# Last layer's split down projection: operand ring of three slots, fold order on the vector engine, and the reordered normalise-and-store tail

A Trainium2 kernel in raw Bass, reviewed for correctness before it was run.

## The reference

~~~python
import jax, jax.numpy as jnp
from jax import lax
import numpy as np
D_MODEL = 1024
BATCH = 1
SEQ = 512
DEPTH = 2
CHUNK = 64
HEAD_DIM = 64
ROPE_THETA = 10000.0
RMS_EPS = 1e-6
A_Q_HEADS = 8
A_KV_HEADS = 2
A_WINDOW = 128
A_WINDOW_CHUNKS = A_WINDOW // CHUNK
B_HEADS = 4
B_LEFT_CHUNKS = 8
REL_CLIP = 128
C_HEADS = 4
C_BLOCK = 128
D_FF = 2816
CONV_WIDTH = 3
A_Q = A_Q_HEADS * HEAD_DIM
A_KV = A_KV_HEADS * HEAD_DIM
B_HD = B_HEADS * HEAD_DIM
C_HD = C_HEADS * HEAD_DIM
IN_SPLITS = [A_Q, A_KV, A_KV, B_HD, B_HD, B_HD, C_HD, C_HD, C_HD, C_HEADS]
N_IN = sum(IN_SPLITS)
N_BRANCH = 3
kernel_name = "hybrid_gated_swa_chunkrel_fox_convglu"
def rmsnorm(x, g):
    xf = x.astype(jnp.float32)
    y = xf * lax.rsqrt(jnp.mean(xf * xf, axis=-1, keepdims=True) + RMS_EPS)
    return (y * g.astype(jnp.float32)).astype(x.dtype)
def rope(t, pos):
    d = t.shape[-1]
    inv = ROPE_THETA ** (-jnp.arange(0, d, 2, dtype=jnp.float32) / d)
    ang = pos[:, None] * inv[None, :]
    cos, sin = jnp.cos(ang)[:, None, :], jnp.sin(ang)[:, None, :]
    tf = t.astype(jnp.float32)
    t1, t2 = tf[..., : d // 2], tf[..., d // 2:]
    return jnp.concatenate([t1 * cos - t2 * sin, t2 * cos + t1 * sin], axis=-1).astype(t.dtype)
def chunk_band(t, n_prev):
    b, s, h, d = t.shape
    nc = s // CHUNK
    tc = t.reshape(b, nc, CHUNK, h, d)
    tp = jnp.pad(tc, ((0, 0), (n_prev, 0), (0, 0), (0, 0), (0, 0)))
    return jnp.concatenate([tp[:, j:j + nc] for j in range(n_prev + 1)], axis=2)
def band_valid(nc, n_prev):
    c = jnp.arange(nc)[:, None]
    kk = jnp.arange((n_prev + 1) * CHUNK)[None, :]
    return (c - n_prev + kk // CHUNK) >= 0
def swa_sink_attention(q, k, v, sinks):
    b, s, hq, d = q.shape
    nc = s // CHUNK
    g = hq // A_KV_HEADS
    n_prev = A_WINDOW_CHUNKS - 1
    qc = q.reshape(b, nc, CHUNK, A_KV_HEADS, g, d)
    kb, vb = chunk_band(k, n_prev), chunk_band(v, n_prev)
    logits = jnp.einsum('bnqhgd,bnkhd->bnhgqk', qc, kb).astype(jnp.float32) * (d ** -0.5)
    valid = band_valid(nc, n_prev)
    logits = jnp.where(valid[None, :, None, None, None, :], logits, -jnp.inf)
    sink = jnp.broadcast_to(sinks.astype(jnp.float32).reshape(1, 1, A_KV_HEADS, g, 1, 1),
                            logits.shape[:-1] + (1,))
    probs = jax.nn.softmax(jnp.concatenate([logits, sink], axis=-1), axis=-1)[..., :-1]
    out = jnp.einsum('bnhgqk,bnkhd->bnqhgd', probs.astype(v.dtype), vb)
    return out.reshape(b, s, hq * d)
def chunk_relpos_attention(q, k, v, rel_table):
    b, s, h, d = q.shape
    nc = s // CHUNK
    n_prev = B_LEFT_CHUNKS
    kw = (n_prev + 1) * CHUNK
    qc = q.reshape(b, nc, CHUNK, h, d)
    kb, vb = chunk_band(k, n_prev), chunk_band(v, n_prev)
    logits = jnp.einsum('bnqhd,bnkhd->bnhqk', qc, kb).astype(jnp.float32) * (d ** -0.5)
    rel = jnp.arange(CHUNK)[:, None] + n_prev * CHUNK - jnp.arange(kw)[None, :]
    idx = jnp.clip(rel, -REL_CLIP, REL_CLIP) + REL_CLIP
    bias = rel_table.astype(jnp.float32)[:, idx]
    logits = logits + bias[None, None]
    valid = band_valid(nc, n_prev)
    logits = jnp.where(valid[None, :, None, None, :], logits, -jnp.inf)
    probs = jax.nn.softmax(logits, axis=-1)
    out = jnp.einsum('bnhqk,bnkhd->bnqhd', probs.astype(v.dtype), vb)
    return out.reshape(b, s, h * d)
def forgetting_attention(q, k, v, log_f):
    b, s, h, d = q.shape
    nb = s // C_BLOCK
    F = jnp.cumsum(log_f, axis=1)
    Fk = F.transpose(0, 2, 1)
    qb = q.reshape(b, nb, C_BLOCK, h, d).transpose(1, 0, 2, 3, 4)
    Fqb = F.reshape(b, nb, C_BLOCK, h).transpose(1, 0, 3, 2)
    starts = jnp.arange(nb) * C_BLOCK
    key_pos = jnp.arange(s)
    def block(args):
        q_blk, Fq, t0 = args
        logits = jnp.einsum('bqhd,bshd->bhqs', q_blk, k).astype(jnp.float32) * (d ** -0.5)
        logits = logits + Fq[..., None] - Fk[:, :, None, :]
        qpos = t0 + jnp.arange(C_BLOCK)
        logits = jnp.where(key_pos[None, :] <= qpos[:, None], logits, -jnp.inf)
        p = jax.nn.softmax(logits, axis=-1)
        return jnp.einsum('bhqs,bshd->bqhd', p.astype(v.dtype), v)
    out = lax.map(block, (qb, Fqb, starts))
    return out.transpose(1, 0, 2, 3, 4).reshape(b, s, h * d)
def hybrid_mixer(xn, w_in, b_f, sinks, rel_table, w_gate, b_gate, w_br_a, w_br_b, w_br_c, w_out):
    b, s, _ = xn.shape
    u = xn @ w_in
    offs = [int(o) for o in np.cumsum(IN_SPLITS)[:-1]]
    qa, ka, va, qb, kb, vb, qc, kc, vc, fc = jnp.split(u, offs, axis=-1)
    pos = jnp.arange(s, dtype=jnp.float32)
    hd = HEAD_DIM
    qa = rope(qa.reshape(b, s, A_Q_HEADS, hd), pos)
    ka = rope(ka.reshape(b, s, A_KV_HEADS, hd), pos)
    ya = swa_sink_attention(qa, ka, va.reshape(b, s, A_KV_HEADS, hd), sinks)
    yb = chunk_relpos_attention(qb.reshape(b, s, B_HEADS, hd), kb.reshape(b, s, B_HEADS, hd),
                                vb.reshape(b, s, B_HEADS, hd), rel_table)
    log_f = jax.nn.log_sigmoid((fc + b_f).astype(jnp.float32))
    yc = forgetting_attention(qc.reshape(b, s, C_HEADS, hd), kc.reshape(b, s, C_HEADS, hd),
                              vc.reshape(b, s, C_HEADS, hd), log_f)
    gates = jax.nn.sigmoid(xn @ w_gate + b_gate).reshape(b, s, N_BRANCH, D_MODEL)
    merged = (gates[:, :, 0] * (ya @ w_br_a) + gates[:, :, 1] * (yb @ w_br_b)
              + gates[:, :, 2] * (yc @ w_br_c))
    return merged @ w_out
def conv_glu_ffn(xn, w_up, conv_w, conv_b, w_down):
    h = xn @ w_up
    s = h.shape[1]
    hp = jnp.pad(h, ((0, 0), (CONV_WIDTH - 1, 0), (0, 0)))
    hc = conv_b
    for j in range(CONV_WIDTH):
        hc = hc + hp[:, j:j + s] * conv_w[j]
    gate, up = jnp.split(hc, 2, axis=-1)
    return (jax.nn.silu(gate) * up) @ w_down
def setup_inputs(seed: int = 0) -> dict:
    key = jax.random.key(seed)
    ks = jax.random.split(key, 20)
    f32 = jnp.float32
    def nrm(k, shape, scale):
        return jax.random.normal(k, shape, f32) * scale
    L = DEPTH
    return {
        "x": nrm(ks[0], (BATCH, SEQ, D_MODEL), 1.0),
        "norm1_g": 1.0 + nrm(ks[1], (L, D_MODEL), 0.02),
        "w_in": nrm(ks[2], (L, D_MODEL, N_IN), D_MODEL ** -0.5),
        "b_f": 3.0 + nrm(ks[3], (L, C_HEADS), 0.5),
        "sinks": nrm(ks[4], (L, A_Q_HEADS), 0.5),
        "rel_bias": nrm(ks[5], (L, B_HEADS, 2 * REL_CLIP + 1), 0.1),
        "w_gate": nrm(ks[6], (L, D_MODEL, N_BRANCH * D_MODEL), D_MODEL ** -0.5),
        "b_gate": nrm(ks[7], (L, N_BRANCH * D_MODEL), 0.02),
        "w_br_a": nrm(ks[8], (L, A_Q, D_MODEL), A_Q ** -0.5),
        "w_br_b": nrm(ks[9], (L, B_HD, D_MODEL), B_HD ** -0.5),
        "w_br_c": nrm(ks[10], (L, C_HD, D_MODEL), C_HD ** -0.5),
        "w_out": nrm(ks[11], (L, D_MODEL, D_MODEL), D_MODEL ** -0.5),
        "norm2_g": 1.0 + nrm(ks[12], (L, D_MODEL), 0.02),
        "w_up": nrm(ks[13], (L, D_MODEL, 2 * D_FF), D_MODEL ** -0.5),
        "conv_w": nrm(ks[14], (L, CONV_WIDTH, 2 * D_FF), CONV_WIDTH ** -0.5),
        "conv_b": nrm(ks[15], (L, 2 * D_FF), 0.02),
        "w_down": nrm(ks[16], (L, D_FF, D_MODEL), D_FF ** -0.5),
        "final_g": 1.0 + nrm(ks[17], (D_MODEL,), 0.02),
    }
def reference(x, norm1_g, w_in, b_f, sinks, rel_bias, w_gate, b_gate, w_br_a, w_br_b, w_br_c,
              w_out, norm2_g, w_up, conv_w, conv_b, w_down, final_g):
    h = x
    for l in range(DEPTH):
        h = h + hybrid_mixer(rmsnorm(h, norm1_g[l]), w_in[l], b_f[l], sinks[l], rel_bias[l],
                             w_gate[l], b_gate[l], w_br_a[l], w_br_b[l], w_br_c[l], w_out[l])
        h = h + conv_glu_ffn(rmsnorm(h, norm2_g[l]), w_up[l], conv_w[l], conv_b[l], w_down[l])
    return rmsnorm(h, final_g)
_drawn_inputs = setup_inputs
def setup_inputs(seed=0):
    import zlib
    import numpy as np
    out = dict(_drawn_inputs(seed))
    spreads = {}
    factors = {'norm1_g': 5.404,
     'sinks': 8.0,
     'rel_bias': 6.722,
     'b_gate': 8.0,
     'norm2_g': 2.786,
     'final_g': 2.873}
    for name, (base, spread) in spreads.items():
        noise = np.random.default_rng([zlib.crc32(name.encode()), seed]).standard_normal(out[name].shape)
        drawn = base * np.exp(spread * noise) if base else spread * noise
        out[name] = __import__('jax').numpy.asarray(drawn.astype(out[name].dtype))
    for name, factor in factors.items():
        out[name] = (out[name] * factor).astype(out[name].dtype)
    return out
~~~

## The kernel before

This version passed the check below.

Parts that the change does not touch are left out, as marked.

~~~python
from contextlib import ExitStack
import concourse.bass as bass
import numpy as np
from concourse import mybir
F32 = mybir.dt.float32
F32R = mybir.dt.float32r
ACT = mybir.ActivationFunctionType
ALU = mybir.AluOpType
P = 128
L = 2
S = 512
D = 1024
C = D // P
T = S // P
HD = 64
Q_SCALE = HD ** -0.5
EPS = 1e-6
A_PAIRS, B_PAIRS, C_PAIRS = 4, 2, 2
PAIRS = A_PAIRS + B_PAIRS + C_PAIRS
REL_CLIP = 128
D_FF = 2816
FF = D_FF // P
HALVES = (12, 10)
KP = FF // 2
STAGE_UNIT = 55
FIRST_PASS, SECOND_PASS = ("p1", "p5", "p6", "p4"), ("p7", "p2", "p3")
FIRST_ENDS = ("p1", "p6", "p5", "p4")
NEG = -1e30
LOWEST = -3e38
WARM = 19
RAW = 4
SPL = 2
SLOT = 8 * P
WIN = [("win", i) for i in range(10)] + [("vg", j) for j in range(C // 2)] + [("win", i) for i in range(10, 14)]
GATES = [u for b in range(3) for p in range(C // 2)
         for u in (("gate", b, 2 * p), ("gate", b, 2 * p + 1), ("proj", b, p))]
WOUT = [("wout", m) for m in range(C)]
MIX = WIN + GATES + WOUT
NMIX = len(MIX)
NUP = 2 * FF
NDOWN = 2 * 2 * C
UNITS = NMIX + NUP + NDOWN
PROJ_K = (A_PAIRS, B_PAIRS, C_PAIRS)
PROJ_K0 = (0, A_PAIRS, A_PAIRS + B_PAIRS)
Q_WIN = {0: 0, 1: 1, 2: 2, 3: 3, 6: 4, 7: 5, 10: 6, 11: 7}
K_WIN = {4: 0, 8: 1, 9: 2, 12: 3, 13: 4}
V_WIN = {5: 0}
ROPE = [0, 1, 2, 3, 4]
V_AT = {7: 0}
RT_COLS_AT = 8
AUG_AT = 15
F_ROW = (64, 0, 96, 32)
REL_AT = 14
F_AT = (3, 2)
MEAN_AT = (1, 0)
CHUNK = 64
CHUNKS = S // CHUNK
A_STEPS = [(g, c) for g in range(A_PAIRS // 2) for c in range(CHUNKS)]
NA = len(A_STEPS)
STEPS = A_STEPS + [(p, t, s) for p in range(A_PAIRS, PAIRS) for t in range(T) for s in range(2)]
NSTEP = len(STEPS)
GROUPS = NSTEP // 8
TURN, PV = 3, 4
NPROB = TURN + 1
SPLIT_QK = [[("qa", 0, 0, 0), ("qa", 1, 0, 0), ("ka", 0, 0, 0), ("ka", 0, 1, 0)], [("qa", 2, 0, 0), ("qa", 3, 0, 0)]]
SPLIT_QK += [[("q", p, s, s) for s in range(2)] + [("k", p - 3, s, to) for s in range(2) for to in (s, 1 - s)]
             for p in range(A_PAIRS, PAIRS)]
QK_AT = [sum(len(x) for x in SPLIT_QK[:p]) for p in range(GROUPS + 1)]
QK_UNIT = 6
BURSTS = [4 * b + 3 for b in range(NA // 4)] + [NA + 8 * b + 7 for b in range(B_PAIRS + C_PAIRS)]
# ... lines 71 to 93 left out
    return ahead, inside, g
AHEAD, INSIDE, GMIX = groups_of_mixer()
NBANK = 4
assert GMIX % NBANK == 0 and NMIX % SPL == 0 and NUP % RAW == 0 and NDOWN % RAW == 0
Q_A11, Q_S2, Q_A12, Q_A22 = range(4)
H2 = S // 2
LAST_W = {"p1": 0, "p5": S, "p6": 2 * S, "p4": 3 * S, "p2": 0, "p3": S, "p7": 2 * S}
LAST_X = {"p1": 0, "p6": H2, "p5": 2 * H2, "p4": 3 * H2, "p2": 0, "p7": H2, "p3": 2 * H2}
SPLITS_1 = ("w01", "x01", "x2", "w23", "x3")
SPLITS_2 = ("w2", "x01", "w01", "x2")
NEEDS = {"p1": "x01", "p5": "x2", "p6": "w23", "p4": "x3", "p7": "x01", "p2": "w01", "p3": "x2"}
def slot_of(q):
    return q - (2 * KP - 4) if q >= 2 * KP - 2 else q % 2
def splits_of(q):
    return SPLITS_1 if q < KP else SPLITS_2
def split_at(q, what):
    before = min(q, KP) * len(SPLITS_1) + max(0, q - KP) * len(SPLITS_2)
    return before + splits_of(q).index(what) + 1
def order_of(q):
    return SECOND_PASS if q >= KP else FIRST_ENDS if q == KP - 1 else FIRST_PASS
def product_at(q, x):
    before = min(q, KP) * len(FIRST_PASS) + max(0, q - KP) * len(SECOND_PASS)
    return before + order_of(q).index(x) + 1
FOLDS = [(x, t) for x in ("u", "v") for t in range(2)]
LATE_FOLDS = [("v22", t) for t in range(2)]
END_FOLDS = [(x, t) for t in range(2) for x in ("c21", "c22")]
FOLD_AT = {x: i + 1 for i, x in enumerate(FOLDS + LATE_FOLDS + END_FOLDS)}
COPIES = [(x, t) for x in ("w", "u", "v", "c21") for t in range(2)]
COPY_AT = {x: i + 1 for i, x in enumerate(COPIES)}
TILE_AT = {(x, t): 2 * i + t + 1 for i, x in enumerate(("p7", "p2", "p3")) for t in range(2)}
LAST_ORDER = (2, 3, 0, 1)
def const_array():
    i, j = np.arange(P)[:, None], np.arange(2 * P)[None, :]
    chunk = S // 8
    parts = {}
    parts["ident"] = np.eye(P)
    parts["mean"] = np.full((P, P), 1.0 / D)
    parts["mask_b"] = np.where(j[:, :P] // chunk <= i // chunk, 0.0, NEG)
    parts["mask_c"] = np.concatenate([np.zeros((P, S - P)), np.where(j[:, :P] <= i, 0.0, NEG)], 1)
    frow = np.zeros((P, 5))
    for f in range(4):
        for part in range(2):
            frow[F_ROW[f] + 2 + part, f] = -1.0
            frow[F_ROW[f] + part, 4] = 1.0
# ... lines 138 to 141 left out
CONST_AT, CONST_COLS = {}, 0
# ... lines 143 to 146 left out
def rotary_table():
    inv = np.float32(10000.0) ** (-np.arange(0, HD, 2, dtype=np.float32) / np.float32(HD))
    ang = np.arange(S, dtype=np.float32)[None, :] * inv.astype(np.float32)[:, None]
    rows = np.tile(ang, (P // (HD // 2), 1)).astype(np.float64)
# ... lines 151 to 162 left out
TURNED = max(turned_at(i) + width(i) for i in range(NSTEP))
# ... lines 164 to 167 left out
RAW_PER_LAYER = [sum(1 for n in range(UNITS) if raw_slot(n) == s) for s in range(RAW)]
RAW_AT_FFN = [sum(1 for n in range(NMIX) if raw_slot(n) == s) for s in range(RAW)]
# ... lines 170 to 174 left out
def build(nc, A):
    with ExitStack() as ctx:
        def sb(name, shape, dt=F32):
            return ctx.enter_context(nc.sbuf_tensor(name, shape, dt))
        def under(name, shape, dt):
            with nc.sbuf_tensor(name, shape, dt) as t:
                return t
        def ps(name):
            return ctx.enter_context(nc.psum_tensor(name, [P, S], F32))
        def sem(name):
            return ctx.enter_context(nc.semaphore(name))
# ... lines 186 to 250 left out
        MERGED_AT = [0, 1, 2, 3, 4, 5, 8, 9]
# ... lines 252 to 263 left out
        HP = S + 2
        pads = q[:, :, :].rearrange("p c s -> p (c s)")[:, 0:4 * HP].rearrange("p (i s) -> p i s", i=4)
        hpad = [[pads[:, 2 * i + j, :] for j in range(2)] for i in range(2)]
        cv = [[k[:, 2 * i + j, :] for j in range(2)] for i in range(2)]
        th = [v[:, j].rearrange("p t d -> p (t d)") for j in range(2)]
        x_raw = act2_f[:, 0:FF * S].rearrange("p (c s) -> p c s", s=S)
        x_four = act2_f[:, 0:FF * S].rearrange("p (k i n) -> p k i n", i=4, n=H2)
        s1_all = s1_f[:, :].rearrange("p (k n) -> p k n", n=H2)
        hg_flat = hg[:, :, :, :].rearrange("p i c s -> p (i c s)")
        raw_flat = raw[:, :, :].rearrange("p r n -> p (r n)")
        w_ops = [[whi[:, :, :].rearrange("p s n -> p (s n)"), wlo[:, :, :].rearrange("p s n -> p (s n)")],
                 [hg_flat[:, 0:4 * S], hg_flat[:, 4 * S:8 * S]]]
        x_ops = [[probT_r[:, 0:2 * S], probT_r[:, 2 * S:4 * S]], [hg_flat[:, 8 * S:10 * S], hg_flat[:, 10 * S:12 * S]]]
        end_ops = act2[:, :, :, :].rearrange("p j c s -> p (j c s)")
        for at in (0, 9 * S):
            w_ops += [[end_ops[:, at:at + 3 * S], end_ops[:, at + 3 * S:at + 6 * S]]]
            x_ops += [[end_ops[:, at + 6 * S:at + 6 * S + 3 * H2], end_ops[:, at + 6 * S + 3 * H2:at + 9 * S]]]
        raw_last = [raw_flat[:, 0:4 * S], raw_flat[:, 4 * S:8 * S], hg_f[:, 12 * S:16 * S]]
        def x_quarter(p, i, n=1):
            return x_four[:, dsl(p, 1), i:i + n, :].rearrange("p k i n -> p (k i n)")
        def s1_of(p):
            if isinstance(p, int) and p == KP - 1:
                return act2_f[:, FF * S:FF * S + H2]
            return s1_all[:, dsl(p, 1), :].rearrange("p k n -> p (k n)")
        staged = [s1_f[:, :], probT[:, :, :].rearrange("p i n -> p (i n)")]
        w_sum, v_sum = [k[:, t, :] for t in range(2)], [k[:, 2 + t, :] for t in range(2)]
        u_sum = [v[:, t].rearrange("p t d -> p (t d)") for t in range(2)]
        bank = [ps(f"dense{i}") for i in range(NBANK)]
        bank_s = [ps("scores0"), ps("scores1")]
# ... lines 293 to 295 left out
        junk_r = tmp[1][:, :]
        bank_of = {"p1": bank_s, "p5": [bank_t, bank_y], "p6": bank[0:2], "p4": bank[2:4],
                   "p2": bank_s, "p3": [bank_t, bank_y], "p7": bank[0:2]}
        for t in range(2):
            y_left[t] = bank_of["p2"][t][:, :]
            y_right[t] = bank_of["p3"][t][:, :]
        raw_in = [sem(f"raw_in{i}") for i in range(RAW)]
# ... lines 303 to 415 left out
        stored = sem("stored")
        past_wait = {e: sem(f"past_wait_{e}") for e in ("sp", "dve", "pool", "act")}
        def wait_alone(eng, name, sem_, value):
            eng.wait_ge(sem_, value)
# ... lines 420 to 470 left out
        def _(sp):
# ... lines 472 to 536 left out
            def load_down_last(l):
                for q_ in range(2 * KP):
# ... lines 539 to 542 left out
                    else:
                        sp.wait_ge(last_l, split_at(q_ - 3, "w23" if q_ - 3 < KP else "w01"))
                    to = raw_last[q_ % 3]
                    p = q_ % KP
# ... lines 547 to 553 left out
                    if q_ == KP:
                        sp.dma_start(gain_row, A["gain_row"]).then_inc(gain_row_in, 16)
            for l in range(L):
                for n in range(NMIX):
# ... lines 558 to 572 left out
                for half in range(1 if l == L - 1 else 2):
                    for j in range(2):
                        load_up_pair(l, half, j, j)
                    with sp.Fori(1, KP if l == L - 1 else HALVES[half] // 2) as it:
                        for jj in range(2):
                            load_up_pair(l, half, it * 2 + jj, jj)
                    if l == L - 1:
                        load_down_last(l)
                    else:
                        load_down(l, half)
                if l + 1 < L:
                    load_next_first(l)
            for i, t in enumerate(LAST_ORDER):
                for half in range(1 if i == T - 1 else 0, 2):
                    sp.wait_ge(o_fin_v if half else o_fin_p, i + 1)
                    sp.dma_start(A["out"][0, t * P:(t + 1) * P, half * S:(half + 1) * S],
                                 out_st[:, t, half * S:(half + 1) * S]).then_inc(stored, 16)
            sp.wait_ge(stored, 2 * T * 16)
        @block.tensor
        def _(pe):
            mm = nc.tensor.matmul
            pe.sem_inc(used.sem, used.head)
            pe.sem_inc(turned.sem, turned.head)
            pe.sem_inc(pv.sem, pv.head)
            pe.sem_inc(scores.sem, scores.head)
            pe.sem_inc(v_turn.sem, v_turn.head)
            def split_mm(out, col, s, xhi, xlo, start, stop, m=P):
                a, b = whi[:, s, col:col + m], wlo[:, s, col:col + m]
                mm(out, a, xhi, start=start, stop=False)
# ... lines 602 to 842 left out
            def down_last(l):
# ... lines 844 to 847 left out
                for q_ in range(2 * KP - 3):
                    for x in order_of(q_):
                        pe.wait_ge(last_l, split_at(q_, NEEDS[x]))
                        if q_ == 0 and x in ("p6", "p4"):
                            pe.wait_ge(hp.sem, hp.at(l, NUP - 3 if x == "p6" else NUP - 1))
                        if q_ == 0 and x == "p4":
                            pe.wait_ge(fin_diff, 3)
                            turn_residual(bank_of["p4"], 0, 2)
                        for t in range(2):
                            if q_ == KP and x == "p3":
                                pe.wait_ge(fold, FOLD_AT[("v", t)])
                            elif q_ == KP:
                                pe.wait_ge(copied, COPY_AT[("u" if x == "p7" else "w", t)])
                            last = tile(q_, x, t, (q_, x) == (0, "p6"), q_ == KP - 1)
                            if q_ == KP - 1 and t == 0:
                                last.then_inc(tile_a, 1)
                        last.then_inc(last_p, 1)
                ends = (2 * KP - 3, 2 * KP - 2, 2 * KP - 1)
                for x in SECOND_PASS:
                    for t in range(2):
                        for q_ in ends:
                            pe.wait_ge(last_l, split_at(q_, NEEDS[x]))
                            last = tile(q_, x, t, False, q_ == ends[2])
                        last.then_inc(tile_b, 1)
# ... lines 872 to 895 left out
        def _(act):
# ... lines 897 to 899 left out
            def split_hi(l, n, s, r, arrived, cols):
                act.wait_ge(raw_in[r], arrived)
                act.wait_ge(used.sem, used.at(l, n - SPL))
                fn(whi[:, s, 0:cols], raw[:, r, 0:cols], ACT.Copy).then_inc(w_hi.sem, 1)
            def split_hi_mixer(l, n):
                split_hi(l, n, n % SPL, raw_slot(n), raw_value(l, n), unit_cols(MIX[n]))
            def split_hi_ffn(l, f, r, cols):
                split_hi(l, NMIX + f, r % SPL, r, raw_value_ffn(l, f, r), cols)
            def gained_hi(m, row, ready):
                act.wait_ge(h_new.sem, ready)
                fn(hg[:, 0, m, :], h[:, m, :], ACT.Copy, scale=gain(row, m)).then_inc(hg_hi.sem, 1)
            def square(m, ready, free_sq):
                act.wait_ge(h_new.sem, ready)
# ... lines 913 to 923 left out
            def sum_hi(l, e):
                act.wait_ge(ssum_done.sem, ssum_done.at(l, e * C - 1))
                fn(ssum_r[:, 0, :], ssum[:, :], ACT.Copy).then_inc(ssum_hi.sem, 1)
            def root(l, e):
                act.wait_ge(ms.sem, ms.at(l, e))
# ... lines 929 to 935 left out
            def first_hi(c):
                act.wait_ge(x_in_s[c], 16)
                fn(hg[:, 0, c, :], h[:, c, :], ACT.Copy, scale=gain(0, c)).then_inc(hg_hi.sem, 1)
            def first_square(c):
                if c >= 2:
# ... lines 941 to 943 left out
            act.wait_ge(half_in, 16)
            fn(whi[:, 0, 0:SLOT // 2], first[:, 0:SLOT // 2], ACT.Copy).then_inc(half_hi, 1)
            for c in range(C):
                first_hi(c)
                if c == 3:
                    act.wait_ge(raw_in[0], 16)
                    fn(whi[:, 0, SLOT // 2:SLOT], raw[:, 0, SLOT // 2:SLOT], ACT.Copy).then_inc(w_hi.sem, 1)
            act.dma_start(conv[:, :], A["conv"]).then_inc(late_in, 16)
            def forget_abs(l):
# ... lines 953 to 955 left out
            def forget_exp(l):
                act.wait_ge(f_abs.sem, f_abs.at(l, 0))
                fn(f_aux[0:4, :], f_aux[0:4, :], ACT.Exp, scale=-1.0).then_inc(f_exp.sem, 1)
            def forget_log(l):
                act.wait_ge(f_exp.sem, f_exp.at(l, 0))
                fn(f_aux[0:4, :], f_aux[0:4, :], ACT.Ln, bias=1.0).then_inc(f_log.sem, 1)
            def forget_hi(l):
                act.wait_ge(f_sum.sem, f_sum.at(l, 0))
                fn(f_part[0], f_cum[0:4, :], ACT.Copy).then_inc(f_hi.sem, 1)
            def split_qk_hi(l, item):
                kind, c, s, to = item
# ... lines 967 to 969 left out
                if kind == "qa":
                    fn(qa_rows(c, 0), q[:, c, :].rearrange("p (c n) -> p c n", n=CHUNK), ACT.Copy).then_inc(qk_hi.sem, 1)
                elif kind == "ka":
                    fn(ka_st[:, s, 0, :], k[:, 0, :], ACT.Copy, scale=own_half[:, s:s + 1]).then_inc(qk_hi.sem, 1)
                elif kind == "q":
                    if c >= A_PAIRS + B_PAIRS:
                        fn(fq[r, 2 * (c - A_PAIRS - B_PAIRS) + s, :], q[r, c, :], ACT.Copy)
                    fn(q_st[c][r, s, :], q[r, c, :], ACT.Copy).then_inc(qk_hi.sem, 1)
                else:
                    fn(k_st(c, s)[to * HD:(to + 1) * HD, 0, :], k[r, c, :], ACT.Copy).then_inc(qk_hi.sem, 1)
            def step_exp_a(l, i):
                _, c = STEPS[i]
# ... lines 982 to 997 left out
            def step_copy(l, i):
                w, at = width(i), turned_at(i)
                act.wait_ge(turned.sem, turned.at(l, i))
                if i < NA:
                    if i % 4 == 0:
                        act.wait_ge(pv.sem, pv.at(l, max(-1, i // 4 - 2)))
                    fn(probT[:, :, at:at + P], pair(bank_t[:, 0:w]), ACT.Copy).then_inc(p_t.sem, 1)
                    return
                if i % 8 == 0:
                    act.wait_ge(pv.sem, pv.at(l, A_PAIRS + (i - NA) // 8 - 1))
                fn(probT[:, i % 2, at:at + w], bank_t[:, 0:w], ACT.Copy).then_inc(p_t.sem, 1)
            def branch_hi(l, p):
                act.wait_ge(pv.sem, pv.at(l, p))
                if p < A_PAIRS:
                    fn(branch_a(p, 0), pair(bank_y[:, :]), ACT.Copy).then_inc(y_hi.sem, 1)
                    return
                fn(act2[:, p, 0, :], bank_y[:, :], ACT.Copy).then_inc(y_hi.sem, 1)
            def attention_step(l, i):
                if i - PV in BURSTS:
# ... lines 1017 to 1033 left out
            def merged_hi(l, m):
                act.wait_ge(summed.sem, summed.at(l, 2 * C + m))
                fn(act2[:, MERGED_AT[m], 0, :], acc[m], ACT.Copy, scale=0.5).then_inc(m_hi.sem, 1)
            def after(l, n):
                u = MIX[n]
                if u[0] == "win" and u[1] in ROPE:
                    rotate(l, n)
                if u[0] == "gate":
# ... lines 1042 to 1045 left out
                    t = tmp[u[2] % 2]
                    fn(t[:, :], t[:, :], ACT.Tanh, scale=0.5, bias=gate_b[:, e:e + 1]).then_inc(gate_t.sem, 1)
                if u[0] == "proj" and u[1] == 2:
                    for m in (2 * u[2], 2 * u[2] + 1):
# ... lines 1050 to 1053 left out
            def conv_tap2(l, i, jj, pair):
# ... lines 1055 to 1059 left out
                fn(cv[i][jj], hpad[i][jj][:, 2:HP], ACT.Identity, scale=cpar(l, i * FF + pair, 2),
                   bias=cpar(l, i * FF + pair, 3)).then_inc(tap2.sem, 1)
            def up_pair(l, half, j, jj, before, store=None):
                f, pair = UP0[half] + 2 * j, PAIR0[half] + j
                if not (half == 0 and isinstance(j, int) and j == 0):
# ... lines 1065 to 1069 left out
                if before or half == 1:
                    split_hi_ffn(l, f + 1, 2 * jj + 1, SLOT)
                if before:
                    gated(l, half, j - 1, 1 - jj)
            def gated(l, half, j, jj):
# ... lines 1075 to 1077 left out
                fn(th[jj], cv[0][jj], ACT.Silu).then_inc(silu.sem, 1)
                if l == L - 1:
                    return
                act.wait_ge(glu.sem, glu.at(l, pair))
                fn(act2[:, dsl(j, 1), 0, :].rearrange("p c s -> p (c s)"), th[jj], ACT.Copy).then_inc(glu_hi.sem, 1)
            def residual_in():
                act.wait_ge(fin_tr, 1)
                for t in range(2):
                    fn(y_sum[1][2 + t], bank_s[t][:, :], ACT.Copy).then_inc(fin_res, 1)
            def last_hi(l, q_, what):
                first = q_ < KP
                s, r = q_ % 2, raw_last[q_ % 3]
                if q_ >= 2 * KP - 2:
                    act.wait_ge(last_l, split_at(KP + (8 if slot_of(q_) == 3 else 4), "x2"))
                elif q_ >= 2:
                    x = {"w01": "p5", "x01": "p6", "x2": "p5", "w23": "p4", "x3": "p4"}[what] if q_ < KP else order_of(q_ - 2)[-1]
                    act.wait_ge(last_p, product_at(q_ - 2, x))
                elif what[0] == "w":
                    act.wait_ge(used.sem, used.at(l, NMIX + NUP - (2 if (q_, what) == (0, "w01") else 1)))
                elif q_ == 1:
                    act.wait_ge(used.sem, used.at(l, NMIX + NUP - 1))
                if what[0] == "w":
                    act.wait_ge(last_in[q_ % 3], 32 * (q_ // 3 + 1))
                elif first and what != "x3":
                    act.wait_ge(pair_sum, 2 * q_ + 2)
                elif first:
                    act.wait_ge(glu.sem, glu.at(l, 2 * q_ + 1))
                elif what == "x01":
                    act.wait_ge(x_sums, q_ - KP + 1)
                if (q_, what) == (0, "x01"):
                    act.wait_ge(staged_out, 16 * KP)
                fn(last_to(q_, what, 0), last_from(q_, what), ACT.Copy).then_inc(last_h, 1)
            def load_staged(p):
                wait_alone(act, "act", staged_out, 16 * p)
# ... lines 1112 to 1115 left out
            def copy_out(x):
                to, source = {"w": (w_sum, "p1"), "u": (u_sum, "p6"), "v": (v_sum, "p5"), "c21": (y_sum[0][2:4], "p4")}[x]
                for t in range(2):
                    if x == "u":
                        act.wait_ge(fold, FOLD_AT[("u", t)])
                    elif t == 0:
                        act.wait_ge(tile_a, 1 + FIRST_ENDS.index(source))
                    else:
                        act.wait_ge(last_p, product_at(KP - 1, source))
                    fn(to[t], bank_of[source][t][:, :], ACT.Copy).then_inc(copied, 1)
            def down_last(l, last):
                for q_ in range(2 * KP):
# ... lines 1128 to 1139 left out
            for l in range(L):
                for n in range(NMIX):
                    if n + 1 == NMIX:
                        split_hi_ffn(l, 0, 0, SLOT)
                    elif (l, n) == (0, 0):
                        act.wait_ge(second_in, 16)
                        fn(whi[:, 1, 0:SLOT // 2], raw[:, 1, 0:SLOT // 2], ACT.Copy).then_inc(second_hi, 1)
                        act.wait_ge(raw_in[1], 16)
                        fn(whi[:, 1, SLOT // 2:SLOT], raw[:, 1, SLOT // 2:SLOT], ACT.Copy).then_inc(w_hi.sem, 1)
                    elif l > 0 or n not in (1, 2):
                        split_hi_mixer(l, n + 1)
# ... lines 1151 to 1183 left out
                after(l, NMIX - 1)
                act.wait_ge(late_in, 16)
                for half in range(1 if l == L - 1 else 2):
                    last = FF - 1 if l == L - 1 else HALVES[half] - 1
                    if half == 0:
                        fn(stat[:, 1, 0:1], eps, ACT.Sqrt)
                        sum_hi(l, 1)
                    up_pair(l, half, 0, 0, False)
                    if half == 0:
                        root(l, 1)
                    up_pair(l, half, 1, 1, True)
                    if l == L - 1:
                        residual_in()
                        act.wait_ge(ssum_done.sem, ssum_done.at(l, C - 1))
                        load_staged(1)
                        up_pair(l, half, 2, 0, True)
                        up_pair(l, half, 3, 1, True, 1)
                        with act.Fori(2, KP) as it:
                            load_staged(it)
                            up_pair(l, half, it * 2, 0, True)
                            up_pair(l, half, it * 2 + 1, 1, True, it)
                        down_last(l, last)
                        continue
                    with act.Fori(1, HALVES[half] // 2) as it:
                        for jj in range(2):
                            up_pair(l, half, it * 2 + jj, jj, True)
                    cols = HALVES[half] // 2 * P
                    done = [None, None]
                    for u, m, part in down_order(half):
# ... lines 1213 to 1226 left out
            def square_left(i, t):
                if i > 0:
                    act.wait_ge(fin_left, i)
                if t > 1:
                    act.wait_ge(fold, FOLD_AT[("c21", t - 2)])
                else:
                    act.wait_ge(tile_b, TILE_AT[("p2", t)])
                fn(junk, y_left[t], ACT.Square, accum_out=mx[:, t:t + 1]).then_inc(fin_left, 1)
            def square_right(i, t):
                if t > 1:
                    act.wait_ge(fold, FOLD_AT[("c22", t - 2)])
                else:
                    act.wait_ge(tile_b, TILE_AT[("p3", t)])
# ... lines 1240 to 1242 left out
            def root_of(i, t):
                act.wait_ge(fin_bias, i + 1)
                act.wait_ge(fin_sq, i + 1)
                fn(stat[:, 0, t:t + 1], nmx[:, t:t + 1], ACT.Sqrt, scale=1.0 / D,
                   bias=sums[:, t:t + 1]).then_inc(fin_root, 1)
            square_left(0, 2)
            square_right(0, 2)
            root_of(0, 2)
            square_left(1, 3)
            square_right(1, 3)
            root_of(1, 3)
            square_left(2, 0)
            square_left(3, 1)
            square_right(2, 0)
            root_of(2, 0)
            square_right(3, 1)
            root_of(3, 1)
            act.wait_ge(fin_rec, T)
            act.wait_ge(fin_yg, 2)
            fn(out_st[:, 1, 0:S], y_gained[1], ACT.Copy, scale=stat[:, 1, 1:2]).then_inc(o_fin_a, 1)
            act.wait_ge(o_fin_a, 1)
            act.dma_start(A["out"][0, P:2 * P, 0:S], out_st[:, 1, 0:S]).then_inc(stored, 16)
        @block.vector
        def _(dve):
            ve = nc.vector
            dve.sem_inc(w_lo.sem, w_lo.head)
            dve.sem_inc(s_max.sem, s_max.head)
            dve.sem_inc(s_neg.sem, s_neg.head)
            dve.sem_inc(s_exp.sem, s_exp.head)
            dve.sem_inc(y_lo.sem, y_lo.head)
            dve.sem_inc(wf_s.sem, wf_s.head)
            dve.sem_inc(glu_lo.sem, glu_lo.head)
            def split_lo(l, n, s, r, cols):
                dve.wait_ge(w_hi.sem, w_hi.at(l, n))
# ... lines 1277 to 1551 left out
            def down_evac(l, half, u, m):
# ... lines 1553 to 1555 left out
                ve.tensor_tensor(h[:, m, :], h[:, m, :], bank[m % NBANK][:, :],
                                 ALU.add).then_inc(h_new.sem if half else h_mid.sem, 1)
            def up_pair(l, half, j, jj, before, before2):
                f = UP0[half] + 2 * j
                if not (half == 0 and isinstance(j, int) and j == 0):
# ... lines 1561 to 1583 left out
            def last_lo(q_, what):
                dve.wait_ge(last_h, split_at(q_, what))
                ve.tensor_tensor(last_to(q_, what, 1), last_from(q_, what), last_to(q_, what, 0).bitcast(F32),
                                 ALU.subtract).then_inc(last_l, 1)
            def weight_sums(p, at):
                b11, t1, t2, t4, t3 = [at[:, i * S:(i + 1) * S] for i in range(5)]
# ... lines 1590 to 1604 left out
            def second_activations(p):
                dve.wait_ge(last_l, split_at(p, "x3"))
                four = x_four[:, p, :, :]
                ve.tensor_tensor(four[:, Q_A11:Q_A22 + 1:Q_A22, :], four[:, Q_A12:Q_A22 + 1, :],
                                 four[:, Q_S2:Q_S2 + 1, :].to_broadcast([P, 2, H2]), ALU.subtract).then_inc(x_sums, 1)
            def residual_difference(i):
                if i == 0:
# ... lines 1612 to 1618 left out
                ve.tensor_tensor(to, to, base, ALU.subtract).then_inc(fin_diff, 1)
            def fold_in(x, t):
                if x == "u":
                    if t == 0:
                        dve.wait_ge(tile_a, 1 + FIRST_ENDS.index("p6"))
                    else:
                        dve.wait_ge(last_p, product_at(KP - 1, "p6"))
                    dve.wait_ge(copied, COPY_AT[("w", t)])
                    to, what = bank_of["p6"][t][:, :], w_sum[t]
# ... lines 1628 to 1632 left out
                elif x == "c22":
                    dve.wait_ge(fold, FOLD_AT[("v22", t)])
                    to, what = y_sum[1][2 + t], bank_of["p7"][t][:, :]
                else:
                    dve.wait_ge(tile_b, TILE_AT[("p7", t)])
                    to, what = y_sum[0][2 + t], bank_of["p7"][t][:, :]
                ve.tensor_tensor(to, to, what, ALU.add).then_inc(fold, 1)
            def down_last(l, last):
                for q_ in range(2 * KP):
                    for what in splits_of(q_):
                        last_lo(q_, what)
                        if (q_, what) == (0, "x2"):
                            hp_evac(l, 0, 1, last, 1)
                    if q_ < KP:
                        second_activations(q_)
                    if q_ == 1:
                        taps(l, 0, 0, last, 1)
                    if q_ == 2:
                        gated(l, 0, last, 1)
                    if q_ == 3:
                        activation_sums(l, KP - 1)
                    if q_ == KP:
                        for x, t in FOLDS:
                            fold_in(x, t)
                    if q_ == KP + 3:
                        for x, t in LATE_FOLDS:
                            fold_in(x, t)
            def halve_gate_bias(l):
                dve.wait_ge(small_in, 16 * l + 16)
                ve.tensor_scalar(gate_b[:, :], small[:, 0:3 * C], 0.5, None, ALU.mult).then_inc(half_b.sem, 1)
            for l in range(L):
                for n in range(NMIX):
                    if n + 1 == NMIX:
                        split_lo_ffn(l, 0, 0, SLOT)
                    elif (l, n) == (0, 0):
                        dve.wait_ge(second_hi, 1)
# ... lines 1669 to 1733 left out
                for half in range(1 if l == L - 1 else 2):
# ... lines 1735 to 1766 left out
                            gated_lo(l, half, last, 1)
                        if done is not None:
                            down_evac(l, half, u - 1, done)
                        done = m if part == 1 else None
                    if half == 1:
                        if l + 1 < L:
                            split_lo_mixer(l + 1, 0)
                        down_evac(l, half, 2 * C - 1, C - 1)
                        norm_lo(l, 2 * C - 1, C - 1, 2 * l + 2)
            def bias_of(i, t):
                dve.wait_ge(fin_left, i + 1)
                ve.tensor_scalar(sums[:, t:t + 1], mx[:, t:t + 1], 1.0 / D, eps, ALU.mult, ALU.add).then_inc(fin_bias, 1)
            def final_out(i, t):
                dve.wait_ge(fin_root, i + 1)
                ve.reciprocal(stat[:, 1, t:t + 1], stat[:, 0, t:t + 1]).then_inc(fin_rec, 1)
                dve.wait_ge(fin_rec, i + 1)
                ve.scalar_tensor_tensor(out=out_st[:, t, S:2 * S], in0=y_right[t], scalar=stat[:, 1, t:t + 1],
                                        in1=gain_row[:, S:2 * S], op0=ALU.mult, op1=ALU.mult).then_inc(o_fin_v, 1)
            def gain_left(i, t):
                dve.wait_ge(fin_left, i + 1)
                ve.tensor_tensor(y_gained[t], y_left[t], gain_row[:, 0:S], ALU.mult).then_inc(fin_yg, 1)
            dve.wait_ge(gain_row_in, 16)
            fold_in("c21", 0)
            fold_in("c22", 0)
            bias_of(0, 2)
            fold_in("c21", 1)
            fold_in("c22", 1)
            final_out(0, 2)
            bias_of(1, 3)
            gain_left(2, 0)
            bias_of(2, 0)
            final_out(1, 3)
            gain_left(3, 1)
            bias_of(3, 1)
            final_out(2, 0)
            final_out(3, 1)
        @block.gpsimd
        def _(pool):
            def add_square(m, ready, own):
                if m == 0:
                    wait_alone(pool, "pool", sq_done.sem, ready)
                    nc.gpsimd.tensor_copy(ssum[:, :], sq[0][:, :]).then_inc(ssum_done.sem, 1)
                else:
                    pool.wait_ge(sq_done.sem, ready)
                    pool.wait_ge(ssum_done.sem, own)
                    nc.gpsimd.tensor_tensor(ssum[:, :], ssum[:, :], sq[m % 2][:, :], ALU.add).then_inc(ssum_done.sem, 1)
            zeros = k[:, 4, 0:2 * P]
            nc.gpsimd.memset(zeros, 0.0).then_inc(wf_zero, 1)
            pool.wait_ge(wf_zero, 1)
            nc.gpsimd.tensor_copy(blank[:, :], zeros).then_inc(wf_zero, 1)
            for l in range(L):
                for e in range(2):
                    if (l, e) == (L - 1, 1):
                        continue
                    for m in range(C):
                        add_square(m, sq_done.at(l, e * C + m), ssum_done.at(l, e * C + m - 1))
            pool.wait_ge(gain_row_in, 16)
            for i, t in enumerate(LAST_ORDER[0:3]):
                if t > 1:
                    pool.wait_ge(fold, FOLD_AT[("c21", t - 2)])
                    nc.gpsimd.tensor_tensor(y_gained[t], y_left[t], gain_row[:, 0:S], ALU.mult).then_inc(fin_yp, 1)
                    pool.wait_ge(fin_yp, i + 1)
                else:
                    pool.wait_ge(fin_yg, 1)
                pool.wait_ge(fin_rec, i + 1)
                nc.gpsimd.tensor_scalar(out_st[:, t, 0:S], y_gained[t], stat[:, 1, t:t + 1], None,
                                        ALU.mult).then_inc(o_fin_p, 1)
def kernel(**inputs):
    import concourse.bacc as bacc
    from concourse.bass_utils import run_bass_kernel_spmd
    a = {name: np.ascontiguousarray(x) for name, x in inputs.items()}
    def chunks(x):
        x = x.reshape(*x.shape[:-1], -1, P)
        return np.moveaxis(x, -1, 0)
    norms = np.stack([a["norm1_g"], a["norm2_g"]], 1).reshape(2 * L, D)
    small = np.zeros((L, P, 3 * C + 9), np.float32)
# ... lines 1843 to 1879 left out
    for name, x in arrays.items():
        arrays[name] = np.ascontiguousarray(x)
        aps[name] = nc.dram_tensor(f"in_{name}", x.shape, F32, kind="ExternalInput").ap()
    aps["w_sums"] = nc.dram_tensor("w_sums", (KP, P, 4 * S), F32, kind="Internal").ap()
    aps["out"] = nc.dram_tensor("out_0", (1, S, D), F32, kind="ExternalOutput").ap()
# ... lines 1885 to 1888 left out
~~~

## The change

The change shortens the end of the last layer. From step `RING` onward, the operands of the fast-multiplication down projection rotate through three slots instead of moving to two extra ones. The "u" folds are to start earlier on the vector engine, so the second pass can begin sooner. `residual_in` moves one pair later. The final normalisation separates the reciprocal from the output multiply, gives one more half tile to the scalar engine, and issues the stores in the order in which the tiles finish.

~~~diff
--- before.py
+++ after.py
@@ -22,8 +22,9 @@
 FF = D_FF // P
 HALVES = (12, 10)
 KP = FF // 2
 STAGE_UNIT = 55
+RING = KP + 5
 FIRST_PASS, SECOND_PASS = ("p1", "p5", "p6", "p4"), ("p7", "p2", "p3")
 FIRST_ENDS = ("p1", "p6", "p5", "p4")
 NEG = -1e30
 LOWEST = -3e38
@@ -102,9 +103,9 @@
 SPLITS_1 = ("w01", "x01", "x2", "w23", "x3")
 SPLITS_2 = ("w2", "x01", "w01", "x2")
 NEEDS = {"p1": "x01", "p5": "x2", "p6": "w23", "p4": "x3", "p7": "x01", "p2": "w01", "p3": "x2"}
 def slot_of(q):
-    return q - (2 * KP - 4) if q >= 2 * KP - 2 else q % 2
+    return q % 2 if q < RING else (q - RING + 2) % 3
 def splits_of(q):
     return SPLITS_1 if q < KP else SPLITS_2
 def split_at(q, what):
     before = min(q, KP) * len(SPLITS_1) + max(0, q - KP) * len(SPLITS_2)
@@ -121,8 +122,9 @@
 COPIES = [(x, t) for x in ("w", "u", "v", "c21") for t in range(2)]
 COPY_AT = {x: i + 1 for i, x in enumerate(COPIES)}
 TILE_AT = {(x, t): 2 * i + t + 1 for i, x in enumerate(("p7", "p2", "p3")) for t in range(2)}
 LAST_ORDER = (2, 3, 0, 1)
+OUT_ORDER = ((2, 1, 1), (2, 0, 1), (3, 1, 2), (0, 1, 3), (3, 0, 2), (1, 1, 4))
 def const_array():
     i, j = np.arange(P)[:, None], np.arange(2 * P)[None, :]
     chunk = S // 8
     parts = {}
@@ -274,11 +276,10 @@
         w_ops = [[whi[:, :, :].rearrange("p s n -> p (s n)"), wlo[:, :, :].rearrange("p s n -> p (s n)")],
                  [hg_flat[:, 0:4 * S], hg_flat[:, 4 * S:8 * S]]]
         x_ops = [[probT_r[:, 0:2 * S], probT_r[:, 2 * S:4 * S]], [hg_flat[:, 8 * S:10 * S], hg_flat[:, 10 * S:12 * S]]]
         end_ops = act2[:, :, :, :].rearrange("p j c s -> p (j c s)")
-        for at in (0, 9 * S):
-            w_ops += [[end_ops[:, at:at + 3 * S], end_ops[:, at + 3 * S:at + 6 * S]]]
-            x_ops += [[end_ops[:, at + 6 * S:at + 6 * S + 3 * H2], end_ops[:, at + 6 * S + 3 * H2:at + 9 * S]]]
+        w_ops += [[end_ops[:, 0:3 * S], end_ops[:, 3 * S:6 * S]]]
+        x_ops += [[end_ops[:, 6 * S:6 * S + 3 * H2], end_ops[:, 6 * S + 3 * H2:9 * S]]]
         raw_last = [raw_flat[:, 0:4 * S], raw_flat[:, 4 * S:8 * S], hg_f[:, 12 * S:16 * S]]
         def x_quarter(p, i, n=1):
             return x_four[:, dsl(p, 1), i:i + n, :].rearrange("p k i n -> p (k i n)")
         def s1_of(p):
@@ -581,13 +582,12 @@
                     else:
                         load_down(l, half)
                 if l + 1 < L:
                     load_next_first(l)
-            for i, t in enumerate(LAST_ORDER):
-                for half in range(1 if i == T - 1 else 0, 2):
-                    sp.wait_ge(o_fin_v if half else o_fin_p, i + 1)
-                    sp.dma_start(A["out"][0, t * P:(t + 1) * P, half * S:(half + 1) * S],
-                                 out_st[:, t, half * S:(half + 1) * S]).then_inc(stored, 16)
+            for t, half, count in OUT_ORDER:
+                sp.wait_ge(o_fin_v if half else o_fin_p, count)
+                sp.dma_start(A["out"][0, t * P:(t + 1) * P, half * S:(half + 1) * S],
+                             out_st[:, t, half * S:(half + 1) * S]).then_inc(stored, 16)
             sp.wait_ge(stored, 2 * T * 16)
         @block.tensor
         def _(pe):
             mm = nc.tensor.matmul
@@ -1086,13 +1086,14 @@
                     fn(y_sum[1][2 + t], bank_s[t][:, :], ACT.Copy).then_inc(fin_res, 1)
             def last_hi(l, q_, what):
                 first = q_ < KP
                 s, r = q_ % 2, raw_last[q_ % 3]
-                if q_ >= 2 * KP - 2:
-                    act.wait_ge(last_l, split_at(KP + (8 if slot_of(q_) == 3 else 4), "x2"))
+                if q_ == RING:
+                    act.wait_ge(last_l, split_at(RING - 1, "x2"))
                 elif q_ >= 2:
-                    x = {"w01": "p5", "x01": "p6", "x2": "p5", "w23": "p4", "x3": "p4"}[what] if q_ < KP else order_of(q_ - 2)[-1]
-                    act.wait_ge(last_p, product_at(q_ - 2, x))
+                    before = q_ - 2 if q_ < RING else q_ - 3
+                    x = {"w01": "p5", "x01": "p6", "x2": "p5", "w23": "p4", "x3": "p4"}[what] if q_ < KP else order_of(before)[-1]
+                    act.wait_ge(last_p, product_at(before, x))
                 elif what[0] == "w":
                     act.wait_ge(used.sem, used.at(l, NMIX + NUP - (2 if (q_, what) == (0, "w01") else 1)))
                 elif q_ == 1:
                     act.wait_ge(used.sem, used.at(l, NMIX + NUP - 1))
@@ -1192,12 +1193,12 @@
                     if half == 0:
                         root(l, 1)
                     up_pair(l, half, 1, 1, True)
                     if l == L - 1:
-                        residual_in()
                         act.wait_ge(ssum_done.sem, ssum_done.at(l, C - 1))
                         load_staged(1)
                         up_pair(l, half, 2, 0, True)
+                        residual_in()
                         up_pair(l, half, 3, 1, True, 1)
                         with act.Fori(2, KP) as it:
                             load_staged(it)
                             up_pair(l, half, it * 2, 0, True)
@@ -1256,13 +1257,14 @@
             square_right(2, 0)
             root_of(2, 0)
             square_right(3, 1)
             root_of(3, 1)
-            act.wait_ge(fin_rec, T)
             act.wait_ge(fin_yg, 2)
-            fn(out_st[:, 1, 0:S], y_gained[1], ACT.Copy, scale=stat[:, 1, 1:2]).then_inc(o_fin_a, 1)
-            act.wait_ge(o_fin_a, 1)
-            act.dma_start(A["out"][0, P:2 * P, 0:S], out_st[:, 1, 0:S]).then_inc(stored, 16)
+            for i, t in enumerate((1, 0)):
+                act.wait_ge(fin_rec, T)
+                fn(out_st[:, t, 0:S], y_gained[t], ACT.Copy, scale=stat[:, 1, t:t + 1]).then_inc(o_fin_a, 1)
+                act.wait_ge(o_fin_a, i + 1)
+                act.dma_start(A["out"][0, t * P:(t + 1) * P, 0:S], out_st[:, t, 0:S]).then_inc(stored, 16)
         @block.vector
         def _(dve):
             ve = nc.vector
             dve.sem_inc(w_lo.sem, w_lo.head)
@@ -1650,11 +1652,14 @@
                     if q_ == 2:
                         gated(l, 0, last, 1)
                     if q_ == 3:
                         activation_sums(l, KP - 1)
+                        if (q_, what) == (KP, "x01"):
+                            fold_in("u", 0)
+                            fold_in("u", 1)
                     if q_ == KP:
-                        for x, t in FOLDS:
-                            fold_in(x, t)
+                        fold_in("v", 0)
+                        fold_in("v", 1)
                     if q_ == KP + 3:
                         for x, t in LATE_FOLDS:
                             fold_in(x, t)
             def halve_gate_bias(l):
@@ -1775,11 +1780,12 @@
                         norm_lo(l, 2 * C - 1, C - 1, 2 * l + 2)
             def bias_of(i, t):
                 dve.wait_ge(fin_left, i + 1)
                 ve.tensor_scalar(sums[:, t:t + 1], mx[:, t:t + 1], 1.0 / D, eps, ALU.mult, ALU.add).then_inc(fin_bias, 1)
-            def final_out(i, t):
+            def reciprocal_of(i, t):
                 dve.wait_ge(fin_root, i + 1)
                 ve.reciprocal(stat[:, 1, t:t + 1], stat[:, 0, t:t + 1]).then_inc(fin_rec, 1)
+            def final_out(i, t):
                 dve.wait_ge(fin_rec, i + 1)
                 ve.scalar_tensor_tensor(out=out_st[:, t, S:2 * S], in0=y_right[t], scalar=stat[:, 1, t:t + 1],
                                         in1=gain_row[:, S:2 * S], op0=ALU.mult, op1=ALU.mult).then_inc(o_fin_v, 1)
             def gain_left(i, t):
@@ -1790,16 +1796,20 @@
             fold_in("c22", 0)
             bias_of(0, 2)
             fold_in("c21", 1)
             fold_in("c22", 1)
+            reciprocal_of(0, 2)
             final_out(0, 2)
             bias_of(1, 3)
             gain_left(2, 0)
             bias_of(2, 0)
+            reciprocal_of(1, 3)
+            bias_of(3, 1)
+            gain_left(3, 1)
             final_out(1, 3)
-            gain_left(3, 1)
-            bias_of(3, 1)
+            reciprocal_of(2, 0)
             final_out(2, 0)
+            reciprocal_of(3, 1)
             final_out(3, 1)
         @block.gpsimd
         def _(pool):
             def add_square(m, ready, own):
@@ -1820,15 +1830,12 @@
                         continue
                     for m in range(C):
                         add_square(m, sq_done.at(l, e * C + m), ssum_done.at(l, e * C + m - 1))
             pool.wait_ge(gain_row_in, 16)
-            for i, t in enumerate(LAST_ORDER[0:3]):
-                if t > 1:
-                    pool.wait_ge(fold, FOLD_AT[("c21", t - 2)])
-                    nc.gpsimd.tensor_tensor(y_gained[t], y_left[t], gain_row[:, 0:S], ALU.mult).then_inc(fin_yp, 1)
-                    pool.wait_ge(fin_yp, i + 1)
-                else:
-                    pool.wait_ge(fin_yg, 1)
+            for i, t in enumerate(LAST_ORDER[0:2]):
+                pool.wait_ge(fold, FOLD_AT[("c21", t - 2)])
+                nc.gpsimd.tensor_tensor(y_gained[t], y_left[t], gain_row[:, 0:S], ALU.mult).then_inc(fin_yp, 1)
+                pool.wait_ge(fin_yp, i + 1)
                 pool.wait_ge(fin_rec, i + 1)
                 nc.gpsimd.tensor_scalar(out_st[:, t, 0:S], y_gained[t], stat[:, 1, t:t + 1], None,
                                         ALU.mult).then_inc(o_fin_p, 1)
 def kernel(**inputs):
~~~

## The check

The check is the build for the chip, then a run in the instruction-level simulator with its race detector on. The run must end, and the outputs must be finite and agree with the reference within bounds. The ways it can end:

A. it passes
B. a data race: two accesses to the same memory (SBUF, PSUM or DRAM) that nothing orders, a PSUM bank conflict among them
C. a semaphore race: a wait that different increments can meet, or an increment or clear that is not ordered with a wait and can change what the wait sees
D. deadlock or hang: instructions wait on each other for ever, whether the build finds the cycle, the simulator stops, or the run times out
E. NaN or inf turns up in an output or on the way
F. wrong values: finite, but they differ from the reference by more than the check allows
G. a read of memory that was never written or still holds another tile's data, or an access out of bounds
H. the build refuses the kernel: no space, an operand or instruction that the hardware rules do not allow, or a check of the builder such as low-precision accumulation
I. the chip stops the program with an error

## The review, before the run

**Fold order on the vector engine (least trusted).** The old `down_last` ran all of `FOLDS` at `q_ == KP`: u0, u1, v0, v1. The new code keeps only the two "v" calls there. The "u" calls move under `if (q_, what) == (KP, "x01"):`, and that line is indented beneath `if q_ == 3:`, beside `activation_sums(l, KP - 1)`.

`KP` is 22 // 2 = 11, so inside that block `q_` is 3 and the test compares 3 with 11. It also sits outside `for what in splits_of(q_)`, where `what` holds only the last split, "x3" when `q_` is 3. It can never be true. No other visible line calls `fold_in("u", ...)`.

The counts follow from the tables.
- `FOLD_AT` is u 1, 2; v 3, 4; v22 5, 6; then 7 to 10 for the end folds.
- `COPY_AT` is w 1, 2; u 3, 4; v 5, 6; c21 7, 8.
- The scalar engine's `copy_out("u", 0)` does `act.wait_ge(fold, FOLD_AT[("u", t)])`, so it needs `fold >= 1`.
- The tensor engine at `q_ == KP`, product p7, waits `copied >= 3`, the copy of u. At p3 it waits `fold >= 3`.

The wait of `fold_in("v", 0)` is in the omitted lines, so both possibilities need closing.
- If it waits for the copied u, the vector engine needs `copied >= 3`, the scalar engine needs `fold >= 1`, and the tensor engine needs `copied >= 3`. `fold` stays at 0 and all three stop.
- If it does not, two v folds bring `fold` to 2, and the tensor engine still needs 3 at p3 of step 11. The next folds are `LATE_FOLDS` at `q_ == KP + 3`, step 14. To reach them the vector engine needs `last_h` for step 13. The scalar engine gives that only after `product_at(11, "p3")`, the very product that is waiting.

Both cases block.

**Three-slot ring.** `RING` is 16. Steps 14 to 21 use slots 0, 1, 2, 0, 1, 2, 0, 1. For `q_ > RING`, `before = q_ - 3` is the last user of the same slot. The largest `before` is 18, and `range(2 * KP - 3)` gives `last_p` increments through step 18. Safe.

Slot 2 occupies the first 9·S columns of `act2`, over activations p = 0 to 4. Step 16 waits `split_at(RING - 1, "x2")`, the end of step 15, which is p = 4. Safe.

Where `out_st` and `y_gained` lie is not shown. They could matter now that slots 0 and 1 stay live to the end, but that tail comes after step 11.

**`residual_in` moved.** It still waits `fin_tr` and increments `fin_res` twice. The consumers' placement is partly hidden. If one blocks the pair before it, the result is again a hang; otherwise the move looks safe.

**Stores.** SP issues six and the scalar engine two, which is 8·16 = 128 and equals `2 * T * 16`. Counts in `OUT_ORDER` match: `o_fin_v` reaches 1 to 4 for tiles 2, 3, 0, 1, and `o_fin_p` reaches 1 and 2 for tiles 2 and 3. Safe.

**Tail order.** Each `reciprocal_of(i, t)` waits `fin_root >= i + 1`, and the matching `bias_of` comes earlier in the vector stream. The scalar engine's square and root order has no cycle with it. `final_out` waits `fin_rec >= i + 1`, which also covers the scalar operand's read after write. The scalar copies wait `fin_yg >= 2` and `fin_rec >= T`. Safe.

**Pool.** It now handles tiles 2 and 3 only, both with t > 1, and `fin_yp` counts 1 and 2 match. Safe.

**Numerics, shapes and bounds.** No formula, dtype or operand width changes. The values would be at risk only if execution got past the missing folds.

Chances: A 2%, B 2%, C 1%, D 93%, E 0.5%, F 1%, G 0.3%, H 0.1%, I 0.1%.

Forecast: D

## The result

The version deadlocked.

~~~text
DeadlockException: Deadlock detected!
simulate(): machine quiescent with 36 timeline(s) still parked — deadlock:
  core 0 I-12555: parked on SemWait { wait: SyncWait { sync_type: semaphore, id: 208, ant_name: Some("copied"), wait_mode: sem_ge_imm, wait_value: Some(5), wait_reg: None }, receive_overhead_ns: 7 }
  core 0 I-12557: parked on DeviceAcquire { device: Engine { engine: DVE, component: WAIT_STAGE }, role: OTHER, parts: DeviceParts { mask: 65535, mode: 0 } }
  core 0 I-12559: parked on DeviceAcquire { device: Engine { engine: DVE, component: WAIT_STAGE }, role: OTHER, parts: DeviceParts { mask: 65535, mode: 0 } }
  core 0 I-12561: parked on DeviceAcquire { device: Engine { engine: DVE, component: WAIT_STAGE }, role: OTHER, parts: DeviceParts { mask: 65535, mode: 0 } }
  core 0 I-12563: parked on DeviceAcquire { device: Engine { engine: DVE, component: WAIT_STAGE }, role: OTHER, parts: DeviceParts { mask: 65535, mode: 0 } }
  core 0 I-12565: parked on DeviceAcquire { device: Engine { engine: DVE, component: WAIT_STAGE }, role: OTHER, parts: DeviceParts { mask: 65535, mode: 0 } }
  core 0 I-12567: parked on DeviceAcquire { device: Engine { engine: DVE, component: WAIT_STAGE }, role: OTHER, parts: DeviceParts { mask: 65535, mode: 0 } }
  core 0 I-12569: parked on DeviceAcquire { device: Engine { engine: DVE, component: WAIT_STAGE }, role: OTHER, parts: DeviceParts { mask: 65535, mode: 0 } }
  core 0 I-12571: parked on DeviceAcquire { device: Engine { engine: DVE, component: WAIT_STAGE }, role: OTHER, parts: DeviceParts { mask: 65535, mode: 0 } }
  core 0 I-12579: parked on DeviceAcquire { device: Engine { engine: DVE, component: ISSUE_QUEUE }, role: OTHER, parts: DeviceParts { mask: 65535, mode: 0 } }
  core 0 I-12756: parked on SemWait { wait: SyncWait { sync_type: semaphore, id: 209, ant_name: Some("fold"), wait_mode: sem_ge_imm, wait_value: Some(7), wait_reg: None }, receive_overhead_ns: 35 }
  core 0 I-12758: parked on DeviceAcquire { device: Engine { engine: Pool, component: WAIT_STAGE }, role: OTHER, parts: DeviceParts { mask: 65535, mode: 0 } }
  core 0 I-6686: parked on DeviceAcquire { device: Engine { engine: PE, component: WAIT_STAGE }, role: OTHER, parts: DeviceParts { mask: 65535, mode: 0 } }
  core 0 I-6686: parked on SemWait { wait: SyncWait { sync_type: semaphore, id: 208, ant_name: Some("copied"), wait_mode: sem_ge_imm, wait_value: Some(3), wait_reg: None }, receive_overhead_ns: 29 }
  core 0 I-6687: parked on DeviceAcquire { device: Engine { engine: PE, compone
~~~

## The repair

A later version passed the same check. Against the failing version:

~~~diff
--- before.py
+++ after.py
@@ -1639,29 +1639,29 @@
                     dve.wait_ge(tile_b, TILE_AT[("p7", t)])
                     to, what = y_sum[0][2 + t], bank_of["p7"][t][:, :]
                 ve.tensor_tensor(to, to, what, ALU.add).then_inc(fold, 1)
             def down_last(l, last):
                 for q_ in range(2 * KP):
                     for what in splits_of(q_):
                         last_lo(q_, what)
                         if (q_, what) == (0, "x2"):
                             hp_evac(l, 0, 1, last, 1)
+                        if (q_, what) == (KP, "x01"):
+                            fold_in("u", 0)
+                            fold_in("u", 1)
                     if q_ < KP:
                         second_activations(q_)
                     if q_ == 1:
                         taps(l, 0, 0, last, 1)
                     if q_ == 2:
                         gated(l, 0, last, 1)
                     if q_ == 3:
                         activation_sums(l, KP - 1)
-                        if (q_, what) == (KP, "x01"):
-                            fold_in("u", 0)
-                            fold_in("u", 1)
                     if q_ == KP:
                         fold_in("v", 0)
                         fold_in("v", 1)
                     if q_ == KP + 3:
                         for x, t in LATE_FOLDS:
                             fold_in(x, t)
             def halve_gate_bias(l):
                 dve.wait_ge(small_in, 16 * l + 16)
                 ve.tensor_scalar(gate_b[:, :], small[:, 0:3 * C], 0.5, None, ALU.mult).then_inc(half_b.sem, 1)
~~~

## Which parts matter

Each of these was run through the same check:

- only the part of the repair at lines 1648 to 1648 (from `if q_ < KP:`) of the failing version: passed the check
- only the part of the repair at lines 1656 to 1658 (from `if (q_, what) == (KP, "x01"):`) of the failing version: deadlocked, as before

## Why

The fault is where the two "u" folds stand in the vector engine's `down_last`:

```
if q_ == 3:
    activation_sums(l, KP - 1)
    if (q_, what) == (KP, "x01"):
        fold_in("u", 0)
        fold_in("u", 1)
```

The inner test is reached only when `q_` is 3, and `KP` is 11. It is also below the loop over `what`, which by then holds "x3", the last entry of `SPLITS_1`. The test is false every time, so no "u" fold is ever emitted. The build raises no objection, because a false Python condition simply emits nothing.

The counts come from the tables. `COPY_AT` gives w 1 and 2, u 3 and 4, v 5 and 6, c21 7 and 8. `FOLD_AT` gives u 1 and 2, v 3 and 4, v22 5 and 6, and c21 for t = 0 is 7.

Take each engine in its own code order.

- The tensor engine finishes step 10 and begins step 11. `SECOND_PASS` starts with p7, and its t = 0 wait is `COPY_AT[("u", 0)]`, which is 3. The message shows this wait as `copied` 3. That wait stands after all of step 10, so the products of step 10 have been issued.
- The scalar engine's `copy_out("u")` waits for `fold` to reach `FOLD_AT[("u", 0)]`, which is 1, before it can raise `copied` to 3.
- The vector engine passes step 11's low splits, which in the scalar engine's waits depend on products of step 9. It then meets `fold_in("v", 0)`. The message shows it parked on `copied` 5, which is `COPY_AT[("v", 0)]`.

In the code shown, only `fold_in` increments `fold`, and the first call the vector engine reaches is now the "v" call. That call needs `copied` 5. Under the numbering of `COPIES`, the copies of u come before the copies of v. The copy of u needs `fold` 1, which no instruction ahead of the "v" fold supplies. The scalar and vector engines therefore hold each other, and the tensor engine waits behind the scalar engine. GPSIMD's wait for `fold` 7 is its later wait for the c21 fold. It is a victim and no part of the cycle.

The repair puts the test inside the `for what` loop, after `last_lo(q_, what)` and the `hp_evac` test. The pair (11, "x01") does occur there, since "x01" is the second entry of `SPLITS_2`. `fold_in("u", 0)` waits for p6's `tile_a` count and for `copied` 1, the copy of w. Both come before any "u" fold is needed. `fold` then reaches 1 and 2, the copies of u follow, and p7 can start.

The runs of parts decide which lines matter. The insertion alone passed, with the dead block still in place. Deleting the dead block alone deadlocked as before. The insertion is therefore the cure, because it restores work that was missing. The deletion is tidying. The three-slot ring, the moved `residual_in`, the store order and the split tail all remain in the version that passed, so they are not the cause.

Two details rest on inference. The wait inside the "v" branch of `fold_in` and the place of `copy_out` in the scalar engine's stream are in omitted lines. The printed message also breaks off before any wait of the scalar engine, so its wait for `fold` 1 follows from the code and is not seen in the message.

## On a chip

It would hang on a chip as well: the missing increments belong to the program itself, so the same semaphore waits could never be met. The Trainium skill, page "Debugging Trainium Hangs", lists an unsatisfiable set of semaphore waits as a cause of kernel hangs. No chip run is shown.

## The review in hindsight

The forecast was right and named the cause. The deciding step was evaluating the guard with numbers: "inside that block `q_` is 3 and the test compares 3 with 11", followed by the check that no other visible line makes the "u" calls.

There is one small flaw. The review split the omitted wait of `fold_in("v", 0)` into a wait for the copied u, at `copied >= 3`, and no such wait. It then concluded "Both cases block." The message shows a wait that neither argument treats: `copied` 5, the copy of v itself. The first argument names 3, and the second assumes that the v folds run. The conclusion holds there too, since that count lies beyond the copies of u. The arguments given for the two cases nevertheless did not cover it, and `COPY_AT` already listed v at 5. The line that holds the wait is left out of the listing, so the exact value could not be read.

## What to carry to other kernels

When a change moves emitted calls under a new condition, evaluate that condition against every enclosing condition and loop with real numbers. A guard that is never true emits nothing, and the build accepted it here. Then, for each semaphore the moved calls increment, list the remaining increments in code order, compare them with each wait, and see what each increment must itself wait for. Here the first "u" wait needed `fold` 1, the earlier source of that increment had vanished, and the next one, the "v" fold, stood behind `copied` 5.
